# A change to a kernel

A Trainium2 kernel in raw Bass. Each change is traced through the code before it is run; then its result is given, and at the end why.

## The inputs

From the reference program:

~~~python
D_MODEL = 1024
BATCH = 1
SEQ = 512
DEPTH = 2
DEC_BATCH = 1
DEC_SEQ = 512
PAST_LEN = 128
DIFF_HEADS = 4
DIFF_DH = 64
DIFF_DV = 2 * DIFF_DH
DIFF_WIDTH = DIFF_HEADS * DIFF_DV
MLA_HEADS = 4
MLA_NOPE = 128
MLA_ROPE = 64
MLA_V = 128
Q_LORA = 256
KV_LORA = 128
MLA_WIDTH = MLA_HEADS * MLA_V
MIX_WIDTH = DIFF_WIDTH + MLA_WIDTH
IN_COLS = 3 * DIFF_WIDTH + Q_LORA + KV_LORA + MLA_ROPE
D_FF = ((8 * D_MODEL + 3 * 256 - 1) // (3 * 256)) * 256
ROPE_THETA = 10000.0
Q_BLOCK = 128
EPS = 1e-6
kernel_name = "hybrid_diffattn_mla_encoder"
_drawn_inputs = setup_inputs
def setup_inputs(seed: int = 0) -> dict:
    key = jax.random.key(seed)
    ks = jax.random.split(key, 20)
    f32 = jnp.float32
    def w(k, shape, fan_in):
        return jax.random.normal(k, shape, f32) * (fan_in ** -0.5)
    def gain(k, shape):
        return 1.0 + 0.05 * jax.random.normal(k, shape, f32)
    return {
        "x_prompt": jax.random.normal(ks[0], (BATCH, SEQ, D_MODEL), f32),
        "x_sample": jax.random.normal(ks[1], (DEC_BATCH, DEC_SEQ, D_MODEL), f32),
        "attn_norm": gain(ks[2], (DEPTH, D_MODEL)),
        "w_in": w(ks[3], (DEPTH, D_MODEL, IN_COLS), D_MODEL),
        "lam_q1": 0.1 * jax.random.normal(ks[4], (DEPTH, DIFF_DH), f32),
        "lam_k1": 0.1 * jax.random.normal(ks[5], (DEPTH, DIFF_DH), f32),
        "lam_q2": 0.1 * jax.random.normal(ks[6], (DEPTH, DIFF_DH), f32),
        "lam_k2": 0.1 * jax.random.normal(ks[7], (DEPTH, DIFF_DH), f32),
        "diff_subln": gain(ks[8], (DEPTH, DIFF_DV)),
        "q_a_norm": gain(ks[9], (DEPTH, Q_LORA)),
        "w_q_b": w(ks[10], (DEPTH, Q_LORA, MLA_HEADS * (MLA_NOPE + MLA_ROPE)), Q_LORA),
        "kv_a_norm": gain(ks[11], (DEPTH, KV_LORA)),
        "w_kv_b": w(ks[12], (DEPTH, KV_LORA, MLA_HEADS * (MLA_NOPE + MLA_V)), KV_LORA),
        "w_o": w(ks[13], (DEPTH, MIX_WIDTH, D_MODEL), MIX_WIDTH),
        "ffn_norm": gain(ks[14], (DEPTH, D_MODEL)),
        "w_gate": w(ks[15], (DEPTH, D_MODEL, D_FF), D_MODEL),
        "w_up": w(ks[16], (DEPTH, D_MODEL, D_FF), D_MODEL),
        "w_down": w(ks[17], (DEPTH, D_FF, D_MODEL), D_FF),
        "final_norm": gain(ks[18], (D_MODEL,)),
    }
def setup_inputs(seed=0):
    import zlib
    import numpy as np
    out = dict(_drawn_inputs(seed))
    spreads = {}
    factors = {'q_a_norm': 8.0, 'kv_a_norm': 5.657}
    for name, (base, spread) in spreads.items():
        noise = np.random.default_rng([zlib.crc32(name.encode()), seed]).standard_normal(out[name].shape)
        drawn = base * np.exp(spread * noise) if base else spread * noise
        out[name] = __import__('jax').numpy.asarray(drawn.astype(out[name].dtype))
    for name, factor in factors.items():
        out[name] = (out[name] * factor).astype(out[name].dtype)
    return out
~~~

## The kernel

This version passes the check below. Parts that the changes do not touch are left out, as marked.

~~~python
from contextlib import ExitStack
import math
import numpy as np
import concourse.bass as bass
from concourse import mybir
from concourse.alu_op_type import AluOpType as ALU
ACT = mybir.ActivationFunctionType
F32 = mybir.dt.float32
F32R = mybir.dt.float32r
I32 = mybir.dt.int32
AX_X = mybir.AxisListType.X
P = 128
D = 1024
KT = D // P
T = 512
NT = T // P
L = 2
B = 2
H = 4
DH = 64
ROPE = 64
NOPE = 128
QL = 256
KVL = 128
FF = 2816
FT = FF // P
FC = FT // 2
CH = 1024
EPS = 1e-6
DIFF_SCALE = DH ** -0.5
MLA_SCALE = (NOPE + ROPE) ** -0.5
LAM_INIT = [0.8 - 0.6 * math.exp(-0.3 * l) for l in range(L)]
SEED = 64
CHUNKS = ([f"dv{j}" for j in range(4)] + ["q0", "k0", "q1", "ckv", "k1", "q2", "k2", "q3", "k3"]
          + ["cq0", "cq1", "kpe", "pe", "kvb", "qn"] + [f"oa{j}" for j in range(4)] + [f"ob{j}" for j in range(4)])
NCH = len(CHUNKS)
FCH = 6
RAW = 3
WS_ATT = 3
WS_FFN = 6
assert NCH % RAW == 0 and NCH % WS_ATT == 0 and FCH % RAW == 0 and FCH % WS_FFN == 0
CHUNKS_LAYER = B * NCH + FC * FCH
UNITS = 2 * H * NT
PE_FILL = {
    0: ["Pa k1"], 1: ["Pb k1"], 2: ["Pa q2"], 3: ["Pb q2"], 4: ["Pa k2"], 5: ["Pb k2"],
    6: ["Pa q3"], 7: ["Pb q3"], 8: ["Pa k3"], 9: ["Pb k3"], 10: ["P cq0"], 11: ["P cq1"], 12: ["Pa kpe"], 13: ["Pb kpe"],
    14: ["P kn0"], 15: ["P pe0", "P qn0"], 16: ["P vm0", "P vm1"], 17: ["P vm2", "P vm3"], 18: ["P kn1", "P qn1"],
    20: ["P kn2", "P qn2"], 21: ["P oa0"], 23: ["P oa1"], 24: ["P kn3", "P qn3"],
    26: ["P oa2"], 27: ["P oa3"], 28: ["P oa4"], 29: ["P oa5"], 30: ["P oa6"],
}
PE_STAT = {1: "ST ckv", 6: "ST y0", 10: "ST y1", 13: "ST cq", 16: "ST y2", 18: "ST y3", 25: "ST n"}
PE_SPREAD = {2: "RB ckv", 7: "RB y0", 11: "RB y1", 14: "RB cq", 17: "RB y2", 19: "RB y3", 26: "RB n"}
ACT_REST = {
    0: ["RH q1"], 2: ["RH k1"], 3: ["SH ckv"], 4: ["RH q2"], 6: ["RH k2"], 8: ["RH q3", "SH y0"], 10: ["RH k3"],
    11: ["LC cq0"], 12: ["SH y1", "LC cq1"], 14: ["RH kpe", "PH kn0", "SH cq"], 15: ["RH pe0", "PH qn0"],
    16: ["RH pe1", "PH vm0", "PH vm1"], 17: ["PH vm2", "PH vm3"], 18: ["SH y2", "PH kn1", "PH qn1"],
    20: ["SH y3", "PH kn2", "PH qn2", "SQ 0", "SQ 1"], 21: ["SQ 2", "SQ 3"], 22: ["SQ 4", "SQ 5"], 23: ["SQ 6", "SQ 7"],
    24: ["PH kn3", "PH qn3"],
}
DVE_REST = {
    0: ["RP q1"], 1: ["RL q1", "RQ ckv"], 2: ["RP k1"], 3: ["AP ckv"], 4: ["AL ckv", "RP q2"], 5: ["RL q2"],
    6: ["RQ y0", "RP k2"], 8: ["AP y0", "RP q3"], 9: ["AL y0", "RL q3"], 10: ["RQ y1", "RP k3"],
    12: ["AP y1"], 13: ["AL y1", "RQ cq"], 14: ["RP kpe", "AP cq", "RL kpe", "PL kn0", "AL cq"],
    15: ["RP pe0", "PL qn0", "RL pe0"], 16: ["RP pe1", "RQ y2", "PL vm0", "PL vm1"], 17: ["RL pe1", "PL vm2", "PL vm3"],
    18: ["AP y2", "RQ y3"], 19: ["AL y2", "PL kn1", "PL qn1"], 20: ["AP y3"], 21: ["AL y3", "PL kn2", "PL qn2"],
    22: ["YL 4", "XO oa0"], 24: ["XO oa1"], 25: ["PL kn3", "PL qn3", "RQ n"], 26: ["YL 5"],
    27: ["XO oa2"], 28: ["XO oa3"], 29: ["XO oa4"], 30: ["YL 6", "XO oa5"], 31: ["XO oa6"],
}
DVE_FIRST = {3: ["RL k1"], 7: ["RL k2"], 11: ["RL k3"]}
def order(text):
    return [tuple(int(w) if w.isdigit() else w for w in item.split()) for item in text]
def tensor_order():
    o = ["V", "P q0", "P k0", "P q1", "P ckv"]
    for i in range(UNITS):
        if i == 16:
            o += ["T 15", "P pe1"]
        o.append(f"S {i}")
        if i in PE_STAT:
            o.append(PE_STAT[i])
        late = [f"A {(i - 3) // 2}"] if i % 2 and 1 < i < 16 else []
        if i == 16:
            o.append("A 7")
        elif i % 2 and i > 17:
            o.append(f"A {(i - 3) // 2}")
        o += PE_FILL.get(i, []) + late
        if i in PE_SPREAD:
            o.append(PE_SPREAD[i])
        if i not in (0, 16):
            o.append(f"T {i - 1}")
    return order(o + ["P oa7", "T 31", "Pa ob0", "A 15", "Pa ob1", "Pb ob0", "Pb ob1"] + [f"P ob{n}" for n in range(2, KT)])
def scalar_order():
    o = ["V", "RH q0", "RH k0", "LC ckv"]
    for i in range(UNITS):
        if i == 16:
            o += ["TH 15"]
        o.append(f"EX {i}")
        if i % 4 == 1 and i > 4:
            o.append(f"YC {i // 4 - 1}")
        if i not in (0, 16):
            o.append(f"TH {i - 1}")
        o += ACT_REST.get(i, [])
    return order(o + ["TH 31", "SN 0", "SN 1", "YC 7"] + [f"SN {k}" for k in range(2, KT)])
def vector_order():
    o = ["V", "RP q0", "RL q0", "RP k0", "RL k0"]
    for i in range(UNITS):
        if i == 16:
            o += ["TL 14", "CB 15", "TL 15"]
        if i > 1 and i not in (16, 17):
            o.append(f"TL {i - 2}")
        if i not in (0, 16):
            o.append(f"CB {i - 1}")
        o += DVE_FIRST.get(i, [])
        o.append(f"MX {i}")
        o += DVE_REST.get(i, [])
    o += ["CB 31", "TL 30", "XO oa7", "AN 0", "AN 1", "TL 31", "AN 2", "LN 0", "AN 3", "YL 7", "LN 1"]
    for n in range(KT):
        o.append(f"XO ob{n}")
        if n + 4 < KT:
            o.append(f"AN {n + 4}")
        if n + 2 < KT:
            o.append(f"LN {n + 2}")
    return order(o)
TENSOR_ORDER, SCALAR_ORDER, VECTOR_ORDER = tensor_order(), scalar_order(), vector_order()
STATS = [s[1] for s in TENSOR_ORDER if s[0] == "RB"]
NSTAT = len(STATS)
TILES = []
for _s in TENSOR_ORDER:
    if _s[0] in ("P", "Pa"):
        TILES.append(_s[1])
TILE = {n: i for i, n in enumerate(TILES)}
NTILE = len(TILES)
assert NTILE == 42 and NTILE % 2 == 0 and NSTAT == 7
def numbered(names):
    return {n: i for i, n in enumerate(names)}
DV_MM = 7
ROPED = numbered([s[1] for s in VECTOR_ORDER if s[0] == "RP"])
ROPE_SPLITS = numbered([(n, c) for n in ROPED for c in range(2 if n[0] in "qp" else 1)])
PLAIN = numbered(["dv0", "dv1", "dv2", "dv3"] + [s[1] for s in VECTOR_ORDER if s[0] == "PL"])
LATENT = numbered([s[1] for s in SCALAR_ORDER if s[0] == "LC"])
OUTS = numbered([s[1] for s in VECTOR_ORDER if s[0] == "XO"])
SQUARED = numbered([(f"y{s[1]}", 0) if s[0] == "YC" else ("ckv", 0) if s[1] == "ckv" else ("cq", int(s[1][2])) if s[0] == "LC"
                    else ("n", s[1]) for s in SCALAR_ORDER if s[0] in ("LC", "SQ") or s[0] == "YC" and s[1] < H])
SQUARES = {}
for _s in STATS:
    _n = {"n": KT, "cq": 2}.get(_s, 1)
    _at = sum(len(v) for v in SQUARES.values())
    SQUARES[_s] = list(range(_at, _at + _n))
NSQ = sum(len(v) for v in SQUARES.values())
NSQ_LAYER = B * NSQ + 2 * KT
NADD = KT
NADD_LAYER = B * NADD + 2 * KT
NSTAT_LAYER = B * NSTAT + 2
NEV = 2 * 16 + 16
RSQRT_LINKS = 12
def chunk_of(tile):
    if tile in ("pe0", "pe1"):
        return CHUNKS.index("pe")
    if tile[:2] == "qn":
        return CHUNKS.index("qn")
    if tile[:2] in ("kn", "vm"):
        return CHUNKS.index("kvb")
    if tile[0] == "o":
        return CHUNKS.index(tile[:2] + str(int(tile[2]) // 2))
    return CHUNKS.index(tile)
CHUNK_FREE = [0, 1, 2, 6] + [DV_MM + max(TILE[t] for t in TILES if chunk_of(t) == j) for j in range(4, NCH)]
NMM = DV_MM + NTILE
FMM = 8 + 2 * KT
FCHUNK_FREE = [2, 3, 6, 7, FMM - 1, FMM - 1]
PRE_LAM = 4
PRE_DVE = PRE_LAM + 4 * L
FINAL = KT + RSQRT_LINKS + 1 + KT
FINAL_ADD = [FINAL * b + KT for b in range(B)]
FINAL_DG = [FINAL * b + KT + RSQRT_LINKS + 1 for b in range(B)]
FINAL_T = [FINAL_DG[b] + k + 1 for b in range(B) for k in range(KT)]
FINAL_SQ = [FINAL * b + k - 1 if k >= 2 else FINAL_ADD[0] * b for b in range(B) for k in range(KT)]
def e_buffer(ev):
    return ev % 6 if ev < 32 else (ev + 2) % 6
def e_before(ev):
    unit = lambda x: x // 2 if x < 32 else x - 16
    old = [x for x in range(ev) if e_buffer(x) == e_buffer(ev)]
    return unit(old[-1]) if old else unit(max(x for x in range(NEV) if e_buffer(x) == e_buffer(ev))) - UNITS
class Count:
    def __init__(self, sem, half=0, step=0, layer=None, seed=SEED, before=0, unit=1):
        self.sem, self.half, self.step, self.seed, self.before, self.unit = sem, half, step, seed, before, unit
        self.layer = layer if layer is not None else B * half + FC * step
    def half_at(self, l, b, j):
        return l * (self.layer * self.unit) + b * (self.half * self.unit) + (self.seed + (self.before + j + 1) * self.unit)
    def step_at(self, l, c, j):
        at = self.before + B * self.half
        return l * (self.layer * self.unit) + c * (self.step * self.unit) + (self.seed + (at + j + 1) * self.unit)
    def layer_at(self, l, j):
        return l * (self.layer * self.unit) + (self.seed + (j + 1) * self.unit)
def encoder_trunk(nc, xT, watt, wffn, tables, gains, lam, out):
    with ExitStack() as ctx:
        KB = 1024
        cursor = [nc.sbuf_base + (-nc.sbuf_base) % 64]
        def region(size):
            at = cursor[0]
            cursor[0] += size
            return at
        def at(name, shape, offset, dt=F32):
            return nc.alloc_sbuf_tensor_at(name, shape, dt, offset=offset)
        def psum(name):
            return ctx.enter_context(nc.psum_tensor(name, [P, T], F32))
# ... lines 205 to 226 left out
        kd = [[at(f"kd{n}_{s}", [P, T], r_qk + (n * 12 + 8 + i * 2) * KB, F32R)
               for i, s in enumerate(("hi", "lo"))] for n in range(2)]
        cq = [[at(f"cq{n}_{s}", [P, T], r_qk + (n * 4 + i * 2) * KB, F32R)
               for i, s in enumerate(("hi", "lo"))] for n in range(2)]
        kpe = [at(f"kpe_{s}", [P, T], r_qk + (8 + i * 2) * KB, F32R) for i, s in enumerate(("hi", "lo"))]
        ckv = [at(f"ckv_{s}", [P, T], r_ckv + i * 2 * KB, F32R) for i, s in enumerate(("hi", "lo"))]
        ymla = [[at(f"ymla{n}_{s}", [P, T], (r_qk + (12 + n * 4 + i * 2) * KB) if n < 3 else r_ckv + i * 2 * KB, F32R)
                 for i, s in enumerate(("hi", "lo"))] for n in range(H)]
        qpe = [at(f"qpe{n}", [P, T], r_h + n * 2 * KB, F32R) for n in range(H)]
        qn = [[at(f"qn{n}_{s}", [P, T], r_h + (16 + n * 4 + i * 2) * KB, F32R)
               for i, s in enumerate(("hi", "lo"))] for n in range(2)]
        kn = [[at(f"kn{n}_{s}", [P, T], r_h + (24 + n * 4 + i * 2) * KB, F32R)
# ... lines 239 to 250 left out
        gated = [at(f"gated{n}", [P, T], r_e + (4 + n * 2) * KB) for n in range(2)]
        sq = [at(f"sq{n}", [P, T], r_s + n * 2 * KB) for n in range(2)]
        acc = at("acc", [P, T], r_s + 4 * KB)
        dg = at("dg", [P, NT, P], r_s + 6 * KB)
        r1 = at("r1", [P, T], r_s + 12 * KB)
# ... lines 256 to 258 left out
        def little(name, n, dt=F32):
            o = small[0]
            small[0] += -(-n * 4 // 32) * 32
            assert small[0] <= cursor[0], name
            return at(name, [P, n], o, dt)
# ... lines 264 to 280 left out
        def sem(name):
            return ctx.enter_context(nc.semaphore(name))
# ... lines 283 to 306 left out
        s_ym_lo = Count(sem("latent_out_lo"), H)
        s_sq = Count(sem("squares"), NSQ, layer=NSQ_LAYER, before=KT)
        s_add = Count(sem("squares_added"), NADD, layer=NADD_LAYER, before=KT)
        s_st = Count(sem("sums_done"), NSTAT, layer=NSTAT_LAYER, before=1)
        s_dg = Count(sem("rstd_diagonal"), NSTAT, layer=NSTAT_LAYER, before=1)
        s_rb = Count(sem("rstd_spread"), NSTAT, layer=NSTAT_LAYER, before=1)
        s_t = Count(sem("normed"), NSQ, layer=NSQ_LAYER, before=KT)
        s_t_hi = Count(sem("normed_hi"), NSQ, layer=NSQ_LAYER, before=KT)
        s_t_lo = Count(sem("normed_lo"), NSQ, layer=NSQ_LAYER, before=KT)
# ... lines 316 to 320 left out
        LINKS_HALF = NSTAT * RSQRT_LINKS + 3 * 16 + 16
# ... lines 322 to 328 left out
        def norm_counts(which, l, b=0):
            if which == "first":
                return (lambda c, j: c.layer_at(l, j)), 0, 0, 0
            if which == "last":
                return (lambda c, j: c.layer_at(l, j)), KT + B * NSQ, KT + B * NADD, 1 + B * NSTAT
            return (lambda c, j: c.half_at(l, b, j)), SQUARES["n"][0], 0, STATS.index("n")
        def product(pe, out_ap, lhs, rhs, first, last):
            nc.tensor.matmul(out_ap, lhs[0], rhs[0], start=first, stop=False)
            nc.tensor.matmul(out_ap, lhs[0], rhs[1], start=False, stop=False)
            return nc.tensor.matmul(out_ap, lhs[1], rhs[0], start=False, stop=last)
        def stacked_product(pe, out_ap, lhs, rhs, first):
            nc.tensor.matmul(out_ap, lhs, rhs[0], start=first, stop=False)
            return nc.tensor.matmul(out_ap, lhs, rhs[1], start=False, stop=True)
        def rope_target(name):
            if name == "kpe":
                return [kpe], None
            n = int(name[-1])
            if name[0] == "p":
                return [qpe[2 * n], qpe[2 * n + 1]], 2
            return (qd[n % 2], 0) if name[0] == "q" else ([kd[n % 2]], None)
        def plain_target(name):
            n = int(name[2])
            if name[:2] == "vm":
                return [v[s][:, n, :] for s in range(2)]
            return [(qn if name[0] == "q" else kn)[n % 2][s][:] for s in range(2)]
        def normed_target(name, q):
            if name[0] == "y":
                n = int(name[1])
                return [ydiff[s][:, n, :] for s in range(2)], ydiff_t[:, n, :]
            if name == "ckv":
                return [ckv[s][:] for s in range(2)], ckv_t[:]
            return [cq[q][s][:] for s in range(2)], cq_t[q][:]
# ... lines 361 to 391 left out
        def _(pool):
# ... lines 393 to 395 left out
            def split(j, slot, raw_at, hi_at):
                src = raw[:, j % RAW, :]
                pool.wait_ge(s_raw[j % RAW].sem, raw_at)
                nc.gpsimd.tensor_tensor(w[slot][0][:], src, zeros_like(src), ALU.add).then_inc(s_hi.sem, 1)
                pool.wait_ge(s_hi.sem, hi_at)
                nc.gpsimd.tensor_tensor(w[slot][1][:], src, w[slot][0][:].bitcast(F32), ALU.subtract).then_inc(s_lo.sem, 1)
            pool.memset(zero[:], 0.0).then_inc(s_pre, 1)
            pool.wait_ge(s_pre, 2)
            def zeros_like(src):
                return zero[:].to_broadcast([P, CH])
            def add_squares(which, l, b=0):
                f, sq0, add0, st0 = norm_counts(which, l, b)
                sq_at = SQUARED[("n", 0)] if which == "tail" else sq0
                for k in range(KT):
                    pool.wait_ge(s_sq.sem, f(s_sq, sq_at + k))
                    if k == 0:
                        pool.wait_ge(s_st.sem, f(s_st, st0 - 1))
                        nc.gpsimd.tensor_tensor(acc[:], sq[0][:], zero[:].to_broadcast([P, T]), ALU.add).then_inc(s_add.sem, 1)
                    else:
                        pool.wait_ge(s_add.sem, f(s_add, add0 + k - 1))
                        nc.gpsimd.tensor_tensor(acc[:], acc[:], sq[k % 2][:], ALU.add).then_inc(s_add.sem, 1)
            def ffn_split(l, c, j):
                split(j, j, s_raw[j % RAW].step_at(l, c, j // RAW), s_hi.step_at(l, c, j))
# ... lines 419 to 439 left out
        def _(pe):
            for c in (s_mm, s_score, s_tr, s_av, s_st, s_rb):
                pe.sem_inc(c.sem, SEED)
            def sums(wait, free, terms):
                pe.wait_ge(*wait)
                pe.wait_ge(*free)
                for m in range(NT):
                    for n, term in enumerate(terms):
                        last = nc.tensor.matmul(bank[tail][:, m:m + 1], term[:, m * P:(m + 1) * P], ones[:, 0:1],
                                                start=n == 0, stop=n == len(terms) - 1)
                last.then_inc(s_st.sem, 1)
            def spread(wait, done):
                pe.wait_ge(*wait)
                nc.tensor.matmul(bank[tail][:], ones[:], dg[:].rearrange("p m t -> p (m t)"), start=True,
                                 stop=True).then_inc(done, 1)
            def norm_sums(which, l, b=0):
                f, sq0, add0, st0 = norm_counts(which, l, b)
                sums((s_add.sem, f(s_add, add0 + KT - 1)), (s_t.sem, f(s_t, sq0 - 1)), [acc])
            def norm_spread(which, l, b=0):
                f, sq0, add0, st0 = norm_counts(which, l, b)
                spread((s_dg.sem, f(s_dg, st0)), s_rb.sem)
            def chunk(l, b, j):
                pe.wait_ge(s_lo.sem, s_lo.half_at(l, b, j))
                return w[j % WS_ATT]
            def bank_read(l, b, i):
                name = TILES[i] if i >= 0 else TILES[NTILE + i]
                back = 0 if i >= 0 else 1
                for table, count in ((ROPED, s_rope_read), (PLAIN, s_plain_lo), (LATENT, s_latent), (OUTS, s_xo)):
                    if name in table:
                        pe.wait_ge(count.sem, count.half_at(l, b, table[name] - back * len(table)))
            def project(l, b, name, halves):
                i = TILE[name]
                dst = bank[i % 2][:]
                wc = chunk(l, b, chunk_of(name))
                if name[0] in "qk" and name[1].isdigit() or name in ("ckv", "kpe", "cq0", "cq1"):
                    ops = [([wc[s][:, k * P:(k + 1) * P] for s in range(2)], [h0[s][:, k, :] for s in range(2)])
                           for k in range(KT)]
                elif name[:2] == "pe":
                    n = int(name[2])
                    pe.wait_ge(s_t_lo.sem, s_t_lo.half_at(l, b, SQUARES["cq"][1]))
                    ops = [([wc[s][:, k * 2 * P + n * P:k * 2 * P + (n + 1) * P] for s in range(2)],
                            [cq[k][s][:] for s in range(2)]) for k in range(2)]
                elif name[:2] == "qn":
                    n = int(name[2])
                    pe.wait_ge(s_t_lo.sem, s_t_lo.half_at(l, b, SQUARES["cq"][1]))
                    ops = [([wc[s][:, k * 4 * P + n * P:k * 4 * P + (n + 1) * P] for s in range(2)],
                            [cq[k][s][:] for s in range(2)]) for k in range(2)]
                elif name[:2] == "kn":
                    n = int(name[2])
                    pe.wait_ge(s_t_lo.sem, s_t_lo.half_at(l, b, SQUARES["ckv"][0]))
                    ops = [([wc[s][:, n * P:(n + 1) * P] for s in range(2)], [ckv[s][:] for s in range(2)])]
                elif name[:2] == "vm":
                    n = int(name[2])
                    ops = [([ckv[s][:, n * P:(n + 1) * P] for s in range(2)], [wc[s][:, 4 * P:8 * P] for s in range(2)])]
                else:
                    n = int(name[2])
# ... lines 496 to 499 left out
                    if name[1] == "a":
                        pe.wait_ge(s_t_lo.sem, s_t_lo.half_at(l, b, SQUARES["y3"][0]))
                lo, hi = {"all": (0, len(ops)), "a": (0, len(ops) // 2), "b": (len(ops) // 2, len(ops))}[halves]
                if lo == 0:
# ... lines 504 to 524 left out
            def scores(l, b, i):
                h, qt = i // NT, i % NT
                at_q = slice(qt * P, (qt + 1) * P)
                for c in range(2 if i < 16 else 1):
# ... lines 529 to 531 left out
                    if ev < 3:
                        pe.wait_ge(s_plain_lo.sem, s_plain_lo.half_at(l, b, PLAIN[f"dv{ev}"]))
                    if i < 16:
                        if qt == 0:
# ... lines 536 to 538 left out
                    else:
                        h -= H
                        if qt == 0:
                            pe.wait_ge(s_plain_lo.sem, s_plain_lo.half_at(l, b, PLAIN[f"qn{h}"]))
                            pe.wait_ge(s_rope_lo.sem, s_rope_lo.half_at(l, b, ROPE_SPLITS[(f"pe{h // 2}", h % 2)]))
                        product(pe, dst, [qn[h % 2][s][:, at_q] for s in range(2)], [kn[h % 2][s][:] for s in range(2)],
                                True, False)
                        last = stacked_product(pe, dst, qpe[h][:, at_q], [kpe[s][:] for s in range(2)], False)
                    last.then_inc(s_score.sem, 1)
            def transposes(l, b, i):
                src = e[e_buffer(2 * i if i < 16 else 16 + i)]
                pe.wait_ge(s_prob.sem, s_prob.half_at(l, b, i))
                pe.wait_ge(s_at_lo.sem, s_at_lo.half_at(l, b, i - 1))
                if i == 0:
                    pe.wait_ge(s_plain_lo.sem, s_plain_lo.half_at(l, b, PLAIN["dv3"]))
                for k in range(NT):
                    last = nc.tensor.transpose(bank[5][:, k * P:(k + 1) * P], src[:, k * P:(k + 1) * P], ident[:])
                last.then_inc(s_tr.sem, 1)
            def apply_values(l, b, a):
# ... lines 558 to 566 left out
                if a == 8:
                    pe.wait_ge(s_plain_lo.sem, s_plain_lo.half_at(l, b, PLAIN["vm3"]))
                dst = bank[6][:, half * 2 * P:(half + 1) * 2 * P]
                for k in range(NT):
# ... lines 571 to 573 left out
            def ffn_step(l, c, first):
                for tt in range(2):
                    for b in range(B):
                        ev = 2 * tt + b
                        hb = h0 if b == 0 else h1
                        for part in range(2):
                            dst = bank[2 * part + ev % 2][:]
                            j = 2 * tt + part
                            pe.wait_ge(s_lo.sem, s_lo.step_at(l, c, j))
                            if not first or ev >= 2:
                                last_read = s_silu if part == 0 else s_gated
                                pe.wait_ge(last_read.sem, last_read.step_at(l, c, ev - 2))
                            elif part == 0:
                                pe.wait_ge(s_xo.sem, s_xo.half_at(l, 1, len(OUTS) - 1))
                            else:
                                pe.wait_ge(s_exp.sem, s_exp.half_at(l, 1, NEV - 1))
                            if first and tt == 0:
                                if b == 0:
                                    pe.wait_ge(s_t_lo.sem, s_t_lo.half_at(l, 1, NSQ - 1))
                                elif part == 0:
                                    norm_spread("last", l)
                            for k in range(KT):
                                if first and ev == 1 and part == 0:
                                    pe.wait_ge(s_t_lo.sem, s_t_lo.layer_at(l, NSQ_LAYER - KT + k))
                                last = product(pe, dst, [w[j][s][:, k * P:(k + 1) * P] for s in range(2)],
                                               [hb[s][:, k, :] for s in range(2)], k == 0, k == KT - 1)
                            last.then_inc(s_mm.sem, 1)
                            if first and ev == 0 and part == 0:
                                norm_sums("last", l)
                for b in range(B):
                    for n in range(KT):
                        ev = b * KT + n
                        if n == 0:
                            pe.wait_ge(s_u_lo.sem, s_u_lo.step_at(l, c, 2 + b))
                            if b == 0:
                                pe.wait_ge(s_lo.sem, s_lo.step_at(l, c, 5))
                        if not first or ev >= 4:
                            pe.wait_ge(s_xf.sem, s_xf.step_at(l, c, ev - 4))
                        elif ev == 0:
                            pe.wait_ge(s_t.sem, s_t.layer_at(l, NSQ_LAYER - 1))
                            pe.wait_ge(s_ym_lo.sem, s_ym_lo.half_at(l, 1, H - 1))
                            pe.wait_ge(s_at_lo.sem, s_at_lo.half_at(l, 1, UNITS - 1))
                        for tt in range(2):
                            last = product(pe, bank[4 + ev % 4][:], [w[4 + tt][s][:, n * P:(n + 1) * P] for s in range(2)],
                                           [u[tt][b][s][:] for s in range(2)], tt == 0, tt == 1)
                        last.then_inc(s_mm.sem, 1)
            pe.wait_ge(s_load, 6 * 16)
            pe.wait_ge(s_pre, PRE_DVE)
            with pe.Fori(0, L) as l:
                pe.wait_ge(s_xf.sem, s_xf.layer_at(l, -1))
                norm_sums("first", l)
                norm_spread("first", l)
                with pe.Fori(0, B) as b:
                    for step in TENSOR_ORDER:
                        kind = step[0]
                        if kind == "V":
                            values(l, b)
                        elif kind in ("P", "Pa", "Pb"):
                            project(l, b, step[1], {"P": "all", "Pa": "a", "Pb": "b"}[kind])
                        elif kind == "S":
                            scores(l, b, step[1])
                        elif kind == "T":
                            transposes(l, b, step[1])
                        elif kind == "A":
                            apply_values(l, b, step[1])
                        elif kind == "ST":
                            name = step[1]
                            if name == "n":
                                wait = (s_add.sem, s_add.half_at(l, b, KT - 1))
                            else:
                                wait = (s_sq.sem, s_sq.half_at(l, b, SQUARED[(name, len(SQUARES[name]) - 1)]))
                            sums(wait, (s_t.sem, s_t.half_at(l, b, SQUARES[name][0] - 1)),
                                 {"cq": sq, "ckv": sq[:1]}.get(name, [acc]))
                        elif kind == "RB":
                            spread((s_dg.sem, s_dg.half_at(l, b, STATS.index(step[1]))), s_rb.sem)
                ffn_step(l, 0, True)
                with pe.Fori(1, FC) as c:
                    ffn_step(l, c, False)
            for b in range(B):
                pe.wait_ge(s_final, FINAL_ADD[b])
                for m in range(NT):
                    last = nc.tensor.matmul(bank[b][:, m:m + 1], acc[:, m * P:(m + 1) * P], ones[:, 0:1], start=True, stop=True)
                last.then_inc(s_pe, 1)
                pe.wait_ge(s_final, FINAL_DG[b])
                nc.tensor.matmul(bank[b][:], ones[:], dg[:].rearrange("p m t -> p (m t)"), start=True, stop=True).then_inc(s_pe, 1)
        @block.scalar
        def _(act):
            for c in (s_plain_hi, s_rope_hi, s_latent, s_exp, s_at_hi, s_oc, s_ym_hi, s_sq, s_t_hi, s_silu, s_u_hi):
                act.sem_inc(c.sem, SEED)
            act.wait_ge(s_load, 6 * 16)
            act.wait_ge(s_pre, PRE_LAM)
            nc.scalar.activation(rc[:, 0:2 * L], lamv[:, 0:2 * L], ACT.Exp).then_inc(s_prea, 1)
            act.wait_ge(s_xload[0], 4 * 16)
            def norm_square(which, l, b, k):
                f, sq0, add0, st0 = norm_counts(which, l, b)
                if k == 0:
                    if which == "first":
                        act.wait_ge(s_xf.sem, s_xf.layer_at(l, -1 - KT))
                    elif which == "tail":
                        act.wait_ge(s_xf.sem, s_xf.layer_at(l, -1))
                        act.wait_ge(s_xo.sem, s_xo.half_at(l, b, -1))
                if which == "last":
                    act.wait_ge(s_xo.sem, s_xo.half_at(l, 1, OUTS[f"ob{k}"]))
                if k < 2:
                    act.wait_ge(s_st.sem, f(s_st, st0 - 1))
                else:
                    act.wait_ge(s_add.sem, f(s_add, add0 + k - 2))
                src = {"first": x[:, 0, k, :], "last": x[:, 1, k, :]}.get(which)
                if src is None:
                    src = x[:, bass.ds(b * -1 + 1, 1), k, :].rearrange("p o t -> p (o t)")
                nc.scalar.activation(sq[k % 2][:], src, ACT.Square).then_inc(s_sq.sem, 1)
            def norm_hi(which, l, b, k):
                f, sq0, add0, st0 = norm_counts(which, l, b)
                hi, full = (h1[0], h1_t) if which == "last" else (h0[0], h0_t)
                act.wait_ge(s_t.sem, f(s_t, sq0 + k))
                nc.scalar.activation(hi[:, k, :], full[:, k, :], ACT.Copy).then_inc(s_t_hi.sem, 1)
            def rope_his(l, b, name):
                dst, scale = rope_target(name)
                act.wait_ge(s_roped.sem, s_roped.half_at(l, b, ROPED[name]))
                for c, d in enumerate(dst):
                    nc.scalar.activation((d if name[0] == "p" else d[0])[:], r1[:], ACT.Copy, scale=1.0 if scale is None else
                                         masks[:, scale + c:scale + c + 1]).then_inc(s_rope_hi.sem, 1)
            def latent_copy(l, b, name):
                i = TILE[name]
                src = bank[i % 2][:]
                n = int(name[2]) if name[1] == "q" else 0
                stat = "cq" if name[1] == "q" else "ckv"
                act.wait_ge(s_mm.sem, s_mm.half_at(l, b, DV_MM + i))
                act.wait_ge(s_st.sem, s_st.half_at(l, b, STATS.index(stat) - 1))
                nc.scalar.activation(sq[n][:], src, ACT.Square).then_inc(s_sq.sem, 1)
                nc.scalar.activation(normed_target(stat, n)[1], src, ACT.Copy).then_inc(s_latent.sem, 1)
            def plain_hi(l, b, name):
                i = TILE[name]
                act.wait_ge(s_mm.sem, s_mm.half_at(l, b, DV_MM + i))
                nc.scalar.activation(plain_target(name)[0], bank[i % 2][:], ACT.Copy,
                                     scale=MLA_SCALE if name[:2] == "qn" else 1.0).then_inc(s_plain_hi.sem, 1)
            def exponentials(l, b, i):
                for ev in ([2 * i, 2 * i + 1] if i < 16 else [16 + i]):
                    act.wait_ge(s_max.sem, s_max.half_at(l, b, ev))
                    act.wait_ge(s_tr.sem, s_tr.half_at(l, b, e_before(ev)))
                    nc.scalar.activation(e[e_buffer(ev)][:], bank[2 + ev % 3][:], ACT.Exp, bias=mx[:, ev:ev + 1],
                                         accum_out=ls[:, ev:ev + 1]).then_inc(s_exp.sem, 1)
            def transposed_hi(l, b, i):
                act.wait_ge(s_tr.sem, s_tr.half_at(l, b, i))
                act.wait_ge(s_av.sem, s_av.half_at(l, b, i // 2 - 2))
                dst = aT[i // 2 % 2][0][:, :, (i % 2) * P:(i % 2 + 1) * P]
                nc.scalar.activation(dst, bank[5][:].rearrange("p (k q) -> p k q", k=NT), ACT.Copy).then_inc(s_at_hi.sem, 1)
            def head_out(l, b, h):
                act.wait_ge(s_av.sem, s_av.half_at(l, b, 2 * h + 1))
                if h < H:
                    act.wait_ge(s_st.sem, s_st.half_at(l, b, STATS.index(f"y{h - 1}") if h else -1))
                    nc.scalar.activation(acc[:], bank[6][:], ACT.Square).then_inc(s_sq.sem, 1)
                    nc.scalar.activation(normed_target(f"y{h}", 0)[1], bank[6][:], ACT.Copy,
                                         scale=gsub[:, bass.ds(l, 1)]).then_inc(s_oc.sem, 1)
                else:
                    nc.scalar.activation(ymla[h - H][0][:], bank[6][:], ACT.Copy).then_inc(s_ym_hi.sem, 1)
            def normed_hi(l, b, name):
                for q, n in enumerate(SQUARES[name]):
                    act.wait_ge(s_t.sem, s_t.half_at(l, b, n))
                    dst, src = normed_target(name, q)
                    nc.scalar.activation(dst[0], src, ACT.Copy).then_inc(s_t_hi.sem, 1)
            with act.Fori(0, L) as l:
                for k in range(KT):
                    norm_square("first", l, 0, k)
                for k in range(KT):
                    norm_hi("first", l, 0, k)
                act.wait_ge(s_xload[1], 4 * 16)
                with act.Fori(0, B) as b:
                    for step in SCALAR_ORDER:
                        kind, what = step[0], step[-1]
                        if kind == "V":
                            for m in range(NT):
                                act.wait_ge(s_mm.sem, s_mm.half_at(l, b, 3 + m))
                                nc.scalar.activation(v[0][:, m, :], bank[2 + m][:], ACT.Copy).then_inc(s_plain_hi.sem, 1)
                        elif kind == "RH":
                            rope_his(l, b, what)
                        elif kind == "LC":
                            latent_copy(l, b, what)
                        elif kind == "PH":
                            plain_hi(l, b, what)
                        elif kind == "EX":
                            exponentials(l, b, what)
                        elif kind == "TH":
                            transposed_hi(l, b, what)
                        elif kind == "YC":
                            head_out(l, b, what)
                        elif kind == "SH":
                            normed_hi(l, b, what)
                        elif kind == "SQ":
# ... lines 763 to 780 left out
            for b in range(B):
                for k in range(KT):
                    n = b * KT + k
                    if FINAL_SQ[n]:
                        act.wait_ge(s_final, FINAL_SQ[n])
                    nc.scalar.activation(sq[k % 2][:], x[:, b, k, :], ACT.Square).then_inc(s_act, 1)
        @block.vector
        def _(dve):
            for c in (s_plain_lo, s_rope_read, s_roped, s_rope_lo, s_xo, s_max, s_prob, s_at_lo, s_ym_lo, s_dg, s_t,
                      s_t_lo, s_gated, s_u_lo, s_xf, s_link):
                dve.sem_inc(c.sem, SEED)
            pre = [2]
            def setup(ins):
                pre[0] += 1
                ins.then_inc(s_pre, 1)
                dve.wait_ge(s_pre, pre[0])
# ... lines 797 to 809 left out
            assert pre[0] == PRE_DVE
            def rsqrt_diagonal(link, width, src, wait, done):
                dve.wait_ge(*wait)
                var = ms[0][:]
                a = ms[1][:]
                link(nc.vector.tensor_scalar(var, src, 1.0 / width, EPS, ALU.mult, ALU.add))
                link(nc.vector.tensor_scalar(yi[:], var.bitcast(I32), 1, None, ALU.logical_shift_right))
                link(nc.vector.tensor_scalar(yy[:].bitcast(I32), yi[:], -1.0, float(0x5F3759DF), ALU.mult, ALU.add))
# ... lines 818 to 823 left out
            def chain(value):
                n = [0]
                def link(ins):
                    ins.then_inc(s_link.sem, 1)
                    dve.wait_ge(s_link.sem, value(n[0]))
                    n[0] += 1
                return link, n
            def norm_rsqrt(which, l, b, link):
                f, sq0, add0, st0 = norm_counts(which, l, b)
                dve.wait_ge(s_rb.sem, f(s_rb, st0 - 1))
                rsqrt_diagonal(link, D, bank[tail][:, 0:NT], (s_st.sem, f(s_st, st0)), s_dg.sem)
            def norm_apply(which, l, b, k):
                f, sq0, add0, st0 = norm_counts(which, l, b)
# ... lines 837 to 850 left out
                dst = h1_t if which == "last" else h0_t
                nc.vector.scalar_tensor_tensor(dst[:, k, :], xk, gk, bank[tail][:], ALU.mult, ALU.mult).then_inc(s_t.sem, 1)
            def norm_lo(which, l, b, k):
                f, sq0, add0, st0 = norm_counts(which, l, b)
                hi, lo, full = (*h1, h1_t) if which == "last" else (*h0, h0_t)
                dve.wait_ge(s_t_hi.sem, f(s_t_hi, sq0 + k))
                nc.vector.tensor_tensor(lo[:, k, :], full[:, k, :], hi[:, k, :].bitcast(F32), ALU.subtract).then_inc(s_t_lo.sem, 1)
            def last_add(l, k):
                f, sq0, add0, st0 = norm_counts("last", l)
                dve.wait_ge(s_sq.sem, f(s_sq, sq0 + k))
                if k == 0:
                    dve.wait_ge(s_st.sem, f(s_st, st0 - 1))
                    nc.vector.tensor_copy(acc[:], sq[0][:]).then_inc(s_add.sem, 1)
                else:
                    dve.wait_ge(s_add.sem, f(s_add, add0 + k - 1))
                    nc.vector.tensor_tensor(acc[:], acc[:], sq[k % 2][:], ALU.add).then_inc(s_add.sem, 1)
            def norm(which, l, link):
                norm_rsqrt(which, l, 0, link)
                for k in range(KT + 1):
                    if k < KT:
                        norm_apply(which, l, 0, k)
                    if k:
                        norm_lo(which, l, 0, k - 1)
            def rope(l, b, name):
                i = TILE[name]
                z = bank[i % 2]
                dve.wait_ge(s_mm.sem, s_mm.half_at(l, b, DV_MM + i))
                q0 = min(n for (tn, c), n in ROPE_SPLITS.items() if tn == name)
                dve.wait_ge(s_rope_lo.sem, s_rope_lo.half_at(l, b, q0 - 1))
                nc.vector.tensor_tensor(r1[:], z[:], cs[:, 0, :], ALU.mult)
                nc.vector.tensor_tensor(r2[0:64, :], z[64:128, :], cs[64:128, 1, :], ALU.mult)
                nc.vector.tensor_tensor(r2[64:128, :], z[0:64, :], cs[0:64, 1, :], ALU.mult).then_inc(s_rope_read.sem, 1)
                dve.wait_ge(s_rope_read.sem, s_rope_read.half_at(l, b, ROPED[name]))
                nc.vector.tensor_tensor(r1[:], r1[:], r2[:], ALU.add).then_inc(s_roped.sem, 1)
            def rope_los(l, b, name):
                q0 = min(n for (tn, c), n in ROPE_SPLITS.items() if tn == name)
                dst, scale = rope_target(name)
                for c, d in enumerate(dst):
                    dve.wait_ge(s_rope_hi.sem, s_rope_hi.half_at(l, b, q0 + c))
                    if name[0] == "p":
                        for own in (32 * c, 64 + 32 * c):
# ... lines 892 to 901 left out
            def add_output(l, b, name):
                i = TILE[name]
                n = int(name[2])
                dve.wait_ge(s_mm.sem, s_mm.half_at(l, b, DV_MM + i))
                if name[1] == "b":
                    dve.wait_ge(s_xo.sem, s_xo.half_at(l, b, OUTS[f"oa{n}"]))
                else:
                    dve.wait_ge(s_xload[1], 4 * 16)
                    dve.wait_ge(s_xf.sem, s_xf.layer_at(l, -1))
                xn = x[:, bass.ds(b, 1), n, :].rearrange("p o t -> p (o t)")
                nc.vector.tensor_tensor(xn, xn, bank[i % 2][:], ALU.add).then_inc(s_xo.sem, 1)
            def plain_lo(l, b, name):
                src = bank[TILE[name] % 2][:]
                hi, lo = plain_target(name)
                dve.wait_ge(s_plain_hi.sem, s_plain_hi.half_at(l, b, PLAIN[name]))
                if name[:2] == "qn":
                    last = nc.vector.scalar_tensor_tensor(lo, src, MLA_SCALE, hi.bitcast(F32), ALU.mult, ALU.subtract)
                else:
                    last = nc.vector.tensor_tensor(lo, src, hi.bitcast(F32), ALU.subtract)
                last.then_inc(s_plain_lo.sem, 1)
            def stat_rsqrt(l, b, name, link):
                n = STATS.index(name)
                dve.wait_ge(s_rb.sem, s_rb.half_at(l, b, n - 1))
                width = {"ckv": KVL, "cq": QL, "n": D}.get(name, P)
                rsqrt_diagonal(link, width, bank[tail][:, 0:NT], (s_st.sem, s_st.half_at(l, b, n)), s_dg.sem)
            def stat_apply(l, b, name):
                dve.wait_ge(s_rb.sem, s_rb.half_at(l, b, STATS.index(name)))
                for q, n in enumerate(SQUARES[name]):
                    dst, src = normed_target(name, q)
                    if name[0] == "y":
                        dve.wait_ge(s_oc.sem, s_oc.half_at(l, b, int(name[1])))
                        nc.vector.tensor_tensor(src, src, bank[tail][:], ALU.mult).then_inc(s_t.sem, 1)
                    else:
                        dve.wait_ge(s_latent.sem, s_latent.half_at(l, b, LATENT["ckv" if name == "ckv" else f"cq{q}"]))
                        o = 3 if name == "ckv" else 1 + q
                        nc.vector.scalar_tensor_tensor(src, src, gsmall[:, bass.ds(l * 4 + o, 1)], bank[tail][:], ALU.mult,
                                                       ALU.mult).then_inc(s_t.sem, 1)
            def stat_lo(l, b, name):
                for q, n in enumerate(SQUARES[name]):
                    dst, src = normed_target(name, q)
                    dve.wait_ge(s_t_hi.sem, s_t_hi.half_at(l, b, n))
                    nc.vector.tensor_tensor(dst[1], src, dst[0].bitcast(F32), ALU.subtract).then_inc(s_t_lo.sem, 1)
            def combine(l, b, i, link):
                evs = [2 * i, 2 * i + 1] if i < 16 else [32 + i - 16]
# ... lines 946 to 1025 left out
            def final(ins):
                ins.then_inc(s_final, 1)
                n[0] += 1
                dve.wait_ge(s_final, n[0])
# ... lines 1030 to 1051 left out
def _tile(w, cols):
    a = w[:, cols]
    return a.reshape(-1, P, len(cols)).transpose(1, 0, 2).reshape(P, -1)
def _pair(base0, base1):
    half = np.arange(DH // 2)
    return np.concatenate([base0 + half, base1 + half, base0 + DH // 2 + half, base1 + DH // 2 + half])
# ... lines 1058 to 1089 left out
def _ffn_chunks(w_gate, w_up, w_down):
    parts = []
    for c in range(FC):
        for f in (2 * c, 2 * c + 1):
            parts += [_tile(w_gate, f * P + np.arange(P)), _tile(w_up, f * P + np.arange(P))]
        for f in (2 * c, 2 * c + 1):
            parts.append(w_down[f * P:(f + 1) * P])
    return np.stack(parts)
def _tables():
# ... lines 1099 to 1101 left out
    cos = np.tile(np.cos(ang.astype(np.float64)), (4, 1))
    sin = np.tile(np.sin(ang.astype(np.float64)), (4, 1))
# ... lines 1104 to 1110 left out
def kernel(x_prompt, x_sample, attn_norm, w_in, lam_q1, lam_k1, lam_q2, lam_k2, diff_subln, q_a_norm, w_q_b, kv_a_norm,
# ... lines 1112 to 1114 left out
    def features(a):
        return np.ascontiguousarray(a.T.reshape(-1, P, a.shape[0]).transpose(1, 0, 2))
# ... lines 1117 to 1135 left out
    args = [nc.dram_tensor(f"in_{n}", v.shape, F32, kind="ExternalInput").ap() for n, v in arrays.items()]
    out = nc.dram_tensor("out_yT", (B, P, KT, T), F32, kind="ExternalOutput").ap()
# ... lines 1138 to 1142 left out
~~~

## The check

Each version is built for the chip and then run in the instruction-level simulator with its race detector on. The run must end, and the outputs must be finite and agree with the reference within bounds. A version can fail by a data race, a semaphore race, a deadlock, NaN or inf, wrong values, a read of memory that it has not written, or a refusal by the build. The simulator fills memory that was never written with NaN and refuses most reads of bytes that still belong to an earlier tile.

## Change 1, to the kernel above

~~~diff
--- before.py
+++ after.py
@@ -31,8 +31,9 @@
 MLA_SCALE = (NOPE + ROPE) ** -0.5
 LAM_INIT = [0.8 - 0.6 * math.exp(-0.3 * l) for l in range(L)]
 SEED = 64
-CHUNKS = ([f"dv{j}" for j in range(4)] + ["q0", "k0", "q1", "ckv", "k1", "q2", "k2", "q3", "k3"]
-          + ["cq0", "cq1", "kpe", "pe", "kvb", "qn"] + [f"oa{j}" for j in range(4)] + [f"ob{j}" for j in range(4)])
+CHUNKS = ([f"dv{j}" for j in range(4)] + [f"{x}{h}" for h in range(H) for x in "qk"]
+          + ["kpe", "ckv", "cq0", "cq1", "pe", "qn", "kvb"]
+          + [f"oa{j}" for j in range(4)] + [f"ob{j}" for j in range(4)])
 NCH = len(CHUNKS)
 FCH = 6
 RAW = 3
@@ -43,37 +44,39 @@
 UNITS = 2 * H * NT
 PE_FILL = {
     0: ["Pa k1"], 1: ["Pb k1"], 2: ["Pa q2"], 3: ["Pb q2"], 4: ["Pa k2"], 5: ["Pb k2"],
-    6: ["Pa q3"], 7: ["Pb q3"], 8: ["Pa k3"], 9: ["Pb k3"], 10: ["P cq0"], 11: ["P cq1"], 12: ["Pa kpe"], 13: ["Pb kpe"],
-    14: ["P kn0"], 15: ["P pe0", "P qn0"], 16: ["P vm0", "P vm1"], 17: ["P vm2", "P vm3"], 18: ["P kn1", "P qn1"],
-    20: ["P kn2", "P qn2"], 21: ["P oa0"], 23: ["P oa1"], 24: ["P kn3", "P qn3"],
-    26: ["P oa2"], 27: ["P oa3"], 28: ["P oa4"], 29: ["P oa5"], 30: ["P oa6"],
+    6: ["Pa q3"], 7: ["Pb q3"], 8: ["Pa k3"], 9: ["Pb k3"], 10: ["P ckv"], 11: ["P kpe"], 12: ["P cq0"], 13: ["P cq1"],
+    14: ["ST cq"], 15: ["P kn0", "RB cq"], 16: ["P vm0", "P vm1"], 17: ["P vm2", "P vm3"], 18: ["P kn1", "P qn1"],
+    20: ["P kn2", "P qn2"], 21: ["P oa0"], 22: ["P oa1"], 24: ["P kn3", "P qn3"], 25: ["P oa2"], 26: ["P oa3"],
+    27: ["P oa4"], 28: ["P oa5"], 29: ["P oa6"],
 }
-PE_STAT = {1: "ST ckv", 6: "ST y0", 10: "ST y1", 13: "ST cq", 16: "ST y2", 18: "ST y3", 25: "ST n"}
-PE_SPREAD = {2: "RB ckv", 7: "RB y0", 11: "RB y1", 14: "RB cq", 17: "RB y2", 19: "RB y3", 26: "RB n"}
+PE_STAT = {6: "ST y0", 10: "ST y1", 12: "ST ckv", 13: "RB ckv", 16: "ST y2",
+           18: "ST y3", 25: "ST n"}
+PE_SPREAD = {7: "RB y0", 11: "RB y1", 17: "RB y2", 19: "RB y3", 26: "RB n"}
 ACT_REST = {
-    0: ["RH q1"], 2: ["RH k1"], 3: ["SH ckv"], 4: ["RH q2"], 6: ["RH k2"], 8: ["RH q3", "SH y0"], 10: ["RH k3"],
-    11: ["LC cq0"], 12: ["SH y1", "LC cq1"], 14: ["RH kpe", "PH kn0", "SH cq"], 15: ["RH pe0", "PH qn0"],
+    0: ["RH q1"], 2: ["RH k1"], 4: ["RH q2"], 6: ["RH k2"], 8: ["SH y0", "RH q3"], 10: ["RH k3"],
+    11: ["LC ckv"], 12: ["SH y1", "RH kpe"], 13: ["SH ckv", "LC cq0"], 15: ["SH cq"],
     16: ["RH pe1", "PH vm0", "PH vm1"], 17: ["PH vm2", "PH vm3"], 18: ["SH y2", "PH kn1", "PH qn1"],
     20: ["SH y3", "PH kn2", "PH qn2", "SQ 0", "SQ 1"], 21: ["SQ 2", "SQ 3"], 22: ["SQ 4", "SQ 5"], 23: ["SQ 6", "SQ 7"],
     24: ["PH kn3", "PH qn3"],
 }
+ACT_FIRST = {14: ["LC cq1"]}
 DVE_REST = {
-    0: ["RP q1"], 1: ["RL q1", "RQ ckv"], 2: ["RP k1"], 3: ["AP ckv"], 4: ["AL ckv", "RP q2"], 5: ["RL q2"],
-    6: ["RQ y0", "RP k2"], 8: ["AP y0", "RP q3"], 9: ["AL y0", "RL q3"], 10: ["RQ y1", "RP k3"],
-    12: ["AP y1"], 13: ["AL y1", "RQ cq"], 14: ["RP kpe", "AP cq", "RL kpe", "PL kn0", "AL cq"],
-    15: ["RP pe0", "PL qn0", "RL pe0"], 16: ["RP pe1", "RQ y2", "PL vm0", "PL vm1"], 17: ["RL pe1", "PL vm2", "PL vm3"],
-    18: ["AP y2", "RQ y3"], 19: ["AL y2", "PL kn1", "PL qn1"], 20: ["AP y3"], 21: ["AL y3", "PL kn2", "PL qn2"],
-    22: ["YL 4", "XO oa0"], 24: ["XO oa1"], 25: ["PL kn3", "PL qn3", "RQ n"], 26: ["YL 5"],
-    27: ["XO oa2"], 28: ["XO oa3"], 29: ["XO oa4"], 30: ["YL 6", "XO oa5"], 31: ["XO oa6"],
+    0: ["RP q1"], 1: ["RL q1"], 2: ["RP k1"], 4: ["RP q2"], 5: ["RL q2"], 6: ["RQ y0", "RP k2"],
+    8: ["AP y0", "RP q3"], 9: ["AL y0", "RL q3"], 10: ["RQ y1", "RP k3"],
+    12: ["AP y1", "RQ ckv", "RP kpe", "AL y1"], 13: ["AP ckv", "RL kpe"], 14: ["AL ckv", "RQ cq"], 15: ["AP cq"],
+    16: ["RP pe1", "RQ y2", "PL vm0", "PL vm1"], 17: ["RL pe1", "PL vm2", "PL vm3"],
+    18: ["AP y2", "RQ y3", "AL y2"], 19: ["PL kn1", "PL qn1"], 20: ["AP y3"], 21: ["AL y3", "PL kn2", "PL qn2"],
+    22: ["YL 4", "XO oa0"], 23: ["XO oa1"], 25: ["PL kn3", "PL qn3", "RQ n"], 26: ["YL 5", "XO oa2"],
+    27: ["XO oa3"], 28: ["XO oa4"], 29: ["XO oa5"], 30: ["YL 6", "XO oa6"],
 }
 DVE_FIRST = {3: ["RL k1"], 7: ["RL k2"], 11: ["RL k3"]}
 def order(text):
     return [tuple(int(w) if w.isdigit() else w for w in item.split()) for item in text]
 def tensor_order():
-    o = ["V", "P q0", "P k0", "P q1", "P ckv"]
+    o = ["V", "P q0", "P k0", "P q1"]
     for i in range(UNITS):
         if i == 16:
-            o += ["T 15", "P pe1"]
+            o += ["P pe0", "P qn0", "T 15", "P pe1"]
         o.append(f"S {i}")
         if i in PE_STAT:
             o.append(PE_STAT[i])
@@ -89,10 +92,11 @@
             o.append(f"T {i - 1}")
     return order(o + ["P oa7", "T 31", "Pa ob0", "A 15", "Pa ob1", "Pb ob0", "Pb ob1"] + [f"P ob{n}" for n in range(2, KT)])
 def scalar_order():
-    o = ["V", "RH q0", "RH k0", "LC ckv"]
+    o = ["V", "RH q0", "RH k0"]
     for i in range(UNITS):
         if i == 16:
-            o += ["TH 15"]
+            o += ["PH kn0", "PH qn0", "RH pe0", "TH 15"]
+        o += ACT_FIRST.get(i, [])
         o.append(f"EX {i}")
         if i % 4 == 1 and i > 4:
             o.append(f"YC {i // 4 - 1}")
@@ -104,7 +108,7 @@
     o = ["V", "RP q0", "RL q0", "RP k0", "RL k0"]
     for i in range(UNITS):
         if i == 16:
-            o += ["TL 14", "CB 15", "TL 15"]
+            o += ["PL kn0", "AL cq", "TL 14", "CB 15", "RP pe0", "PL qn0", "RL pe0", "TL 15"]
         if i > 1 and i not in (16, 17):
             o.append(f"TL {i - 2}")
         if i not in (0, 16):
@@ -123,6 +127,8 @@
 TENSOR_ORDER, SCALAR_ORDER, VECTOR_ORDER = tensor_order(), scalar_order(), vector_order()
 STATS = [s[1] for s in TENSOR_ORDER if s[0] == "RB"]
 NSTAT = len(STATS)
+_ACC = [n for n in STATS if n != "cq"]
+ACC_BEFORE = dict(zip(_ACC[1:], _ACC))
 TILES = []
 for _s in TENSOR_ORDER:
     if _s[0] in ("P", "Pa"):
@@ -642,8 +648,7 @@
                                 wait = (s_add.sem, s_add.half_at(l, b, KT - 1))
                             else:
                                 wait = (s_sq.sem, s_sq.half_at(l, b, SQUARED[(name, len(SQUARES[name]) - 1)]))
-                            sums(wait, (s_t.sem, s_t.half_at(l, b, SQUARES[name][0] - 1)),
-                                 {"cq": sq, "ckv": sq[:1]}.get(name, [acc]))
+                            sums(wait, (s_t.sem, s_t.half_at(l, b, SQUARES[name][0] - 1)), sq if name == "cq" else [acc])
                         elif kind == "RB":
                             spread((s_dg.sem, s_dg.half_at(l, b, STATS.index(step[1]))), s_rb.sem)
                 ffn_step(l, 0, True)
@@ -699,8 +704,8 @@
                 n = int(name[2]) if name[1] == "q" else 0
                 stat = "cq" if name[1] == "q" else "ckv"
                 act.wait_ge(s_mm.sem, s_mm.half_at(l, b, DV_MM + i))
-                act.wait_ge(s_st.sem, s_st.half_at(l, b, STATS.index(stat) - 1))
-                nc.scalar.activation(sq[n][:], src, ACT.Square).then_inc(s_sq.sem, 1)
+                act.wait_ge(s_st.sem, s_st.half_at(l, b, STATS.index(ACC_BEFORE[stat]) if stat == "ckv" else STATS.index(stat) - 1))
+                nc.scalar.activation((acc if stat == "ckv" else sq[n])[:], src, ACT.Square).then_inc(s_sq.sem, 1)
                 nc.scalar.activation(normed_target(stat, n)[1], src, ACT.Copy).then_inc(s_latent.sem, 1)
             def plain_hi(l, b, name):
                 i = TILE[name]
@@ -721,7 +726,7 @@
             def head_out(l, b, h):
                 act.wait_ge(s_av.sem, s_av.half_at(l, b, 2 * h + 1))
                 if h < H:
-                    act.wait_ge(s_st.sem, s_st.half_at(l, b, STATS.index(f"y{h - 1}") if h else -1))
+                    act.wait_ge(s_st.sem, s_st.half_at(l, b, STATS.index(ACC_BEFORE[f"y{h}"]) if h else -1))
                     nc.scalar.activation(acc[:], bank[6][:], ACT.Square).then_inc(s_sq.sem, 1)
                     nc.scalar.activation(normed_target(f"y{h}", 0)[1], bank[6][:], ACT.Copy,
                                          scale=gsub[:, bass.ds(l, 1)]).then_inc(s_oc.sem, 1)
~~~

### Trace

1. Hunks in order.
- `CHUNKS`: weight chunks reordered, affecting slots `j % 3` and `CHUNK_FREE`.
- `PE_FILL`, `PE_STAT`, `PE_SPREAD`: `ckv` moves late, `kpe` becomes whole, `cq` statistics move, and `oa` tiles come earlier. This touches banks 0/1 and `tail`.
- `ACT_REST`, new `ACT_FIRST`, `DVE_REST`: matching moves.
- `tensor_order`, `scalar_order`, `vector_order`: `pe0`, `qn0` and parts of `kn0` go to the start of i=16.
- `ACC_BEFORE`: map of earlier users of `acc`.
- `sums`: `ckv` now reads `acc`.
- `latent_copy`, `head_out`: `ckv` square goes to `acc`, with new `s_st` indices.

2. Sizes and numbering. `CHUNKS` has 4+8+7+8 = 27 names, divisible by 3. `TILES` is q0 k0 q1 k1 q2 k2 q3 k3 (0-7), ckv 8, kpe 9, cq0 10, cq1 11, kn0 12, pe0 13, qn0 14, pe1 15, vm0-3 16-19, kn1 20, qn1 21, kn2 22, qn2 23, oa0 24, oa1 25, kn3 26, qn3 27, oa2-oa7 28-33, ob 34-41. That is 42. The RB order gives `STATS` = y0, y1, ckv, cq, y2, y3, n, seven entries. Both asserts hold.

3. Does each counter's increment order match its numbering? `SQUARES` becomes y0:0, y1:1, ckv:2, cq:3-4, y2:5, y3:6, n:7-14. AP, SH and AL each run y0, y1, ckv, cq, y2, y3; n follows through AN, SN and LN. `SQUARED` comes from the scalar order: y0, y1, ckv, y2, cq0, cq1, y3, n from 7. Here y2 precedes cq while the sums take cq first. `ST cq` waits for index 5 and `ST y2` for index 3, both through `SQUARED`, so the inversion is carried correctly. RP, RH and RL all run k3, kpe, pe0, pe1 at the end. PL and PH both run kn0, qn0, vm0-3, kn1, qn1, and so on. `LATENT` is ckv, cq0, cq1. The counts are consistent.

4. Chunk slots. kpe=12 (slot 0), ckv=13 (slot 1), cq0=14 (2), cq1=15 (0), pe=16 (1), qn=17 (2), kvb=18 (0), oa0=19 (1), oa1=20 (2). Tensor takes ckv before kpe; `chunk` waits for `s_lo` of 13, so both are resident. Slot 0 is released for cq1 at tile 9, through `CHUNK_FREE`'s maximum over tiles. kvb needs cq1's tile 11, which precedes kn0. Chunk 19 needs pe1, tile 15; chunk 20 needs qn3, tile 27, and its first user oa2 is tile 28. Chunk 21 needs kn3, tile 26. No chunk waits for a later user. The packing in `_attention_chunks` is left out, so whether it follows the names cannot be read.

5. Is `acc` overwritten while its sum is pending? `_ACC` is y0, y1, ckv, y2, y3, n. `LC ckv` at ACT 11 waits for `ST y1` (PE 10). `YC 2` at ACT 13 waits for `ACC_BEFORE["y2"]` = ckv, whose sum runs at PE 12. `YC 3` waits for `ST y2`, `YC 1` for `ST y0`, and `YC 0` for index -1, the sum before the half. The pool's accumulation for n waits for index n-1, y3. Every writer follows the last reader. In `sq`, cq0 and cq1 wait for `ST ckv`, which follows the previous n sum in Tensor order; that sum waited for `s_add`. `norm_square` k<2 in this half waits for y3, after `ST cq`. Closed by `act.wait_ge(s_st.sem, ...)`.

6. `tail` bank and `dg`. `ST ckv` waits for `s_t` index 1, AP y1. `RQ ckv` waits for RB y1 and ST ckv. `RB ckv` at PE 13 waits for its `s_dg`. `ST cq` at PE 14 waits for index 2, AP ckv. `RQ cq` waits for RB ckv and ST cq; `RB cq` at PE 15 follows. `ST y2` waits for index 4, the second AP cq. No access to the bank meets another.

7. Can units 11 to 13 block? ACT 11 `LC ckv` needs tile 8 (PE 10) and ST y1. PE 12 `ST ckv` needs that and AP y1; AP y1 is ahead of RQ ckv on Vector and needs RB y1 from PE 11. P cq0 needs `s_latent` of ckv. T 11 needs CB 11 and TL 10. `AL y1` at DVE 12 needs SH y1, behind TH 11, which needs T 11 at PE 12: reachable. At PE 13 RB ckv needs RQ ckv (DVE 12), and P cq1 needs the read of kpe (DVE 12). A 5 needs TL 11 (DVE 13). `YC 2` needs A 5. SH ckv needs AP ckv at DVE 13, which needs only RB ckv. It progresses.

8. Units 14 to 16. `LC cq1` precedes EX 14 and needs tile 11 from PE 13. PE 14 `ST cq` needs it and AP ckv. DVE 14 AL ckv needs SH ckv (ACT 13), then RQ cq needs ST cq. PE 15 P kn0 needs AL ckv and latent cq0, then RB cq. Crossing into 16: P pe0 needs AL cq, which follows PL kn0, which needs PH kn0, which needs tile 12. SH cq at ACT 15 needs AP cq at DVE 15. P qn0 needs PL kn0. T 15 needs CB 15 and TL 14, both before RP pe0. P pe1 needs pe0's read by RP pe0. TH 15 comes after RH pe0, which needs RP pe0; that needs neither T 15 nor TH 15. TL 15 comes last. No cycle.

9. Overlays. `kpe` shares bytes with `kd[0]`, holding k2, read by scores 8 to 11. RH kpe now runs at ACT 12. Its source tile 9 is issued on Tensor after `S 11`; the Trainium skill's TensorE page says matmuls complete in program order, so `s_mm` for tile 9 covers S 11. The chain through RP and `s_roped` carries that to ScalarE. `cq` lies from `r_qk`; its hi is written at ACT 15, after the same scores. `kn`, `qn` and `qpe` share `r_h`. The last projections from `h0` are cq1 at tile 11, before kn0 tile 12 and pe0 tile 13 whose completion gates those writes. The places of `ckv_t` and `cq_t` are left out; ckv_t's life now meets cq_t's, and nothing printed shows a shared place.

10. Banks 0/1 and later tiles. Tile 10 waits for latent ckv, 11 for kpe's read, 12 for latent cq0, 13 for latent cq1, 14 for PL kn0, 15 for pe0's read. oa1 at PE 22 needs PL qn2 (DVE 21); kn3 needs XO oa0 (22); qn3 needs XO oa1 (23). oa2 at PE 25 needs PL kn3 at DVE 25, after MX 25, which needs only S 25, issued earlier. oa3 needs PL qn3. oa4 at PE 27 needs XO oa2 at DVE 26; oa5 needs XO oa3 (27), oa6 XO oa4 (28), oa7 XO oa5 (29), ob0 XO oa6 (30). YL 5 at DVE 26 needs YC 5 from ACT 25 and A 11 from PE 25. These all close.

11. Operands. `acc` is an SBUF fp32 tile, as ScalarE output and as the stationary operand in `sums`, both already its uses for y0. Readers of kpe in scores wait for `pe` splits numbered after kpe. Values of ckv reach kn0 by `s_t_lo` index 2.

12. Forecast: the change should hold. The riskiest new access is the ckv square written into `acc` between y1 and y2, closed by `ACC_BEFORE` on both sides. The remaining doubt is the unseen packing and the unseen places of `ckv_t` and `cq_t`.

Verdict before the run: it passes the check (chance of passing: 82 in 100).

### Result

The version passed the check.

## Why change 1 passed

A near version deadlocked:

~~~text
DeadlockException: Deadlock detected!
simulate(): machine quiescent with 7 timeline(s) still parked — deadlock:
  Core 0: PE waits for DVE, DVE waits for ACT, ACT waits for PE.
  The program has branches, so an instruction said to be still to come may never run.
  Core 0: PE is stuck at I-2252 (RegisterAlu, just before kernel.py:342): normed_lo (Sem135) is 75 and must be >= 77. DVE I-5096 (TensorTensor, kernel.py:862) adds 1 on each pass of its loop, and DVE is stuck in that loop at I-6076; 30 more instructions would add to it.
[cut]
~~~

From that version to this one:

~~~diff
--- before.py
+++ after.py
@@ -55,5 +55,5 @@
 ACT_REST = {
     0: ["RH q1"], 2: ["RH k1"], 4: ["RH q2"], 6: ["RH k2"], 8: ["SH y0", "RH q3"], 10: ["RH k3"],
-    11: ["LC ckv"], 12: ["SH y1", "RH kpe"], 13: ["SH ckv", "LC cq0"],
+    11: ["LC ckv"], 12: ["SH y1", "RH kpe"], 13: ["SH ckv", "LC cq0"], 15: ["SH cq"],
     16: ["RH pe1", "PH vm0", "PH vm1"], 17: ["PH vm2", "PH vm3"], 18: ["SH y2", "PH kn1", "PH qn1"],
     20: ["SH y3", "PH kn2", "PH qn2", "SQ 0", "SQ 1"], 21: ["SQ 2", "SQ 3"], 22: ["SQ 4", "SQ 5"], 23: ["SQ 6", "SQ 7"],
~~~

The easiest place to break is the handover of `cq` around unit 16. PE's `P pe0` waits for `s_t_lo` at `SQUARES["cq"][1]`, index 4. That increment comes from `AL cq` on Vector, which waits in `stat_lo` for `s_t_hi`. Only `SH cq` on Scalar supplies it, and `15: ["SH cq"]` places it before `PH kn0` and `PH qn0`.

The near version lacks just that entry. In the first half of layer 0 the target is 64 + 8 + 4 + 1 = 77, the value the message demands. The 75 it reports is index 2, the low part of `ckv`. Vector would be parked in `AL cq`, and Scalar would have passed `PH kn0` and be waiting in `PH qn0` for the `qn0` tile, which PE issues after `P pe0`. The exact Vector and Scalar waits are likely, as the printed part of the message does not say which semaphores they wait on.

With the entry present, `SH cq` needs `AP cq`, which needs `RB cq`; PE issues that in unit 15, before `P pe0`. The rule comes from the code: each engine's order must place the producer of a wait before any step that depends on that wait.

The other moved risk, `acc` shared by `y1`, `ckv` and `y2`, is closed by the `ACC_BEFORE` waits.

The trace in hindsight. The forecast was right. Step 8 decided it: it traced `P pe0` back through `AL cq`, `SH cq` and `AP cq` and found no cycle; steps 5 and 6 closed the reuse of `acc`, `dg` and the tail bank.

Step 7 is false in "which needs only RB ckv": `stat_apply` also waits for `s_latent` of `ckv`, given by `LC ckv` at ACT 11, and `AP ckv` queues behind `MX 13`. The conclusion stands.

The chunk packing in step 4 and the places of `ckv_t` and `cq_t` in step 9 rested on left-out lines. The pass settles those doubts for the simulator on these inputs, and nothing about the chip.

To carry over. When statistics steps are moved between per-engine order tables, check that each square, sum, spread, apply, high and low step still appears once, and that each producer stands before any step of its engine that depends on its result.
